# Scratch destination of the ScalarE sum-of-squares pass in the pre-MoE RMS norm, and its overlap with early routing data

A Trainium2 kernel in raw Bass, reviewed for correctness before it was run.

## The reference

~~~python
import math
import jax, jax.numpy as jnp
from jax import lax
import numpy as np
D_MODEL = 1024
BATCH = 1
SEQ = 512
DEPTH = 2
CHUNK = 64
Q_BLOCK = 128
N_MIXERS = 2
N_CONV_LAYERS = (DEPTH + 1) // 2
N_ATTN_LAYERS = DEPTH // 2
CONV_WIDTH = 31
N_HEADS = 8
HEAD_DIM = D_MODEL // N_HEADS // 2
V_DIM = 2 * HEAD_DIM
N_GROUPS = 4
EXPERTS_PER_GROUP = 8
N_EXPERTS = N_GROUPS * EXPERTS_PER_GROUP
TOP_K = 2
D_EXPERT = D_MODEL // 2
ROW_BLOCK = 256
EPS = 1e-6
kernel_name = "hybrid_conv_diffattn_hmoe"
def rms_norm(x, g):
    xf = x.astype(jnp.float32)
    y = xf * lax.rsqrt(jnp.mean(xf * xf, axis=-1, keepdims=True) + EPS)
    return (y * g.astype(jnp.float32)).astype(x.dtype)
def layer_norm(x, g, b):
    xf = x.astype(jnp.float32)
    mu = jnp.mean(xf, axis=-1, keepdims=True)
    var = jnp.mean(jnp.square(xf - mu), axis=-1, keepdims=True)
    y = (xf - mu) * lax.rsqrt(var + EPS)
    return (y * g.astype(jnp.float32) + b.astype(jnp.float32)).astype(x.dtype)
def lambda_init_fn(layer_idx):
    return 0.8 - 0.6 * math.exp(-0.3 * layer_idx)
def conformer_conv(h, w_in, b_in, dw, dw_b, ln_g, ln_b, w_out, b_out):
    u = h @ w_in + b_in
    a, g = jnp.split(u, 2, axis=-1)
    u = a * jax.nn.sigmoid(g)
    u = lax.conv_general_dilated(
        u, dw[:, None, :].astype(u.dtype), window_strides=(1,),
        padding=[(CONV_WIDTH - 1, 0)],
        dimension_numbers=("NWC", "WIO", "NWC"),
        feature_group_count=D_MODEL) + dw_b
    u = jax.nn.silu(layer_norm(u, ln_g, ln_b))
    return u @ w_out + b_out
def diff_attention(h, w_qkv, q_g, k_g, lq1, lk1, lq2, lk2, subln_g, w_o, lambda_init):
    B, S, _ = h.shape
    qkv = h @ w_qkv
    q, k, v = jnp.split(qkv, 3, axis=-1)
    q = rms_norm(q.reshape(B, S, N_HEADS, 2, HEAD_DIM), q_g) * (HEAD_DIM ** -0.5)
    k = rms_norm(k.reshape(B, S, N_HEADS, 2, HEAD_DIM), k_g)
    q = q.transpose(0, 2, 3, 1, 4)
    k = k.transpose(0, 2, 3, 1, 4)
    v = v.reshape(B, S, N_HEADS, V_DIM).transpose(0, 2, 1, 3)
    lam = (jnp.exp(jnp.sum(lq1.astype(jnp.float32) * lk1.astype(jnp.float32)))
           - jnp.exp(jnp.sum(lq2.astype(jnp.float32) * lk2.astype(jnp.float32)))
           + lambda_init)
    outs = []
    for start in range(0, S, Q_BLOCK):
        end = start + Q_BLOCK
        qb = q[:, :, :, start:end]
        kb = k[:, :, :, :end]
        vb = v[:, :, :end]
        s = jnp.einsum("bhcqd,bhckd->bhcqk", qb, kb).astype(jnp.float32)
        q_chunk = (start + jnp.arange(Q_BLOCK)) // CHUNK
        k_chunk = jnp.arange(end) // CHUNK
        mask = k_chunk[None, :] <= q_chunk[:, None]
        p = jax.nn.softmax(jnp.where(mask, s, -jnp.inf), axis=-1)
        a = p[:, :, 0] - lam * p[:, :, 1]
        outs.append(jnp.einsum("bhqk,bhkd->bhqd", a.astype(vb.dtype), vb))
    o = jnp.concatenate(outs, axis=2)
    o = rms_norm(o, subln_g) * (1.0 - lambda_init)
    o = o.transpose(0, 2, 1, 3).reshape(B, S, D_MODEL)
    return o @ w_o
def hierarchical_moe(h, w_grp, b_grp, w_exp, b_exp, w1, w3, w2):
    B, S, D = h.shape
    T = B * S
    hf = h.reshape(T, D)
    h32 = hf.astype(jnp.float32)
    grp_prob = jax.nn.softmax(h32 @ w_grp.astype(jnp.float32) + b_grp.astype(jnp.float32), axis=-1)
    grp_p, grp_idx = lax.top_k(grp_prob, 1)
    exp_logits = (h32 @ w_exp.astype(jnp.float32) + b_exp.astype(jnp.float32)
                  ).reshape(T, N_GROUPS, EXPERTS_PER_GROUP)
    sel = jnp.take_along_axis(exp_logits, grp_idx[:, :, None], axis=1)[:, 0]
    top_p, top_j = lax.top_k(jax.nn.softmax(sel, axis=-1), TOP_K)
    gates = grp_p * top_p / jnp.sum(top_p, axis=-1, keepdims=True)
    experts = grp_idx * EXPERTS_PER_GROUP + top_j
    A = T * TOP_K
    flat_e = experts.reshape(-1)
    order = jnp.argsort(flat_e)
    e_sorted = flat_e[order]
    tok_sorted = order // TOP_K
    gate_sorted = gates.reshape(-1)[order]
    counts = jnp.bincount(flat_e, length=N_EXPERTS)
    starts = jnp.cumsum(counts) - counts
    padded = (counts + ROW_BLOCK - 1) // ROW_BLOCK * ROW_BLOCK
    pad_ends = jnp.cumsum(padded)
    pad_starts = pad_ends - padded
    dest = pad_starts[e_sorted] + jnp.arange(A) - starts[e_sorted]
    n_blocks = -(-A // ROW_BLOCK) + N_EXPERTS
    row_tok = jnp.zeros((n_blocks * ROW_BLOCK,), jnp.int32).at[dest].set(tok_sorted)
    block_e = jnp.minimum(
        jnp.searchsorted(pad_ends, jnp.arange(n_blocks) * ROW_BLOCK, side="right"),
        N_EXPERTS - 1)
    xb = hf[row_tok].reshape(n_blocks, ROW_BLOCK, D)
    def expert_block(args):
        xr, e = args
        return (jax.nn.silu(xr @ w1[e]) * (xr @ w3[e])) @ w2[e]
    yb = lax.map(expert_block, (xb, block_e)).reshape(n_blocks * ROW_BLOCK, D)
    y_assign = yb[dest] * gate_sorted[:, None].astype(yb.dtype)
    out = jnp.zeros((T, D), dtype=yb.dtype).at[tok_sorted].add(y_assign)
    return out.reshape(B, S, D)
def setup_inputs(seed: int = 0) -> dict:
    key = jax.random.key(seed)
    ks = iter(jax.random.split(key, 32))
    f32 = jnp.float32
    def nrm(shape, scale):
        return jax.random.normal(next(ks), shape, f32) * scale
    def gain(shape):
        return 1.0 + nrm(shape, 0.02)
    D, NC, NA = D_MODEL, N_CONV_LAYERS, N_ATTN_LAYERS
    return {
        "x": nrm((BATCH, SEQ, D), 1.0),
        "norm1_g": gain((DEPTH, D)),
        "norm2_g": gain((DEPTH, D)),
        "conv_w_in": nrm((NC, D, 2 * D), D ** -0.5),
        "conv_b_in": nrm((NC, 2 * D), 0.02),
        "conv_dw": nrm((NC, CONV_WIDTH, D), CONV_WIDTH ** -0.5),
        "conv_dw_b": nrm((NC, D), 0.02),
        "conv_ln_g": gain((NC, D)),
        "conv_ln_b": nrm((NC, D), 0.02),
        "conv_w_out": nrm((NC, D, D), D ** -0.5),
        "conv_b_out": nrm((NC, D), 0.02),
        "attn_w_qkv": nrm((NA, D, 3 * D), D ** -0.5),
        "attn_q_g": gain((NA, HEAD_DIM)),
        "attn_k_g": gain((NA, HEAD_DIM)),
        "attn_lq1": nrm((NA, HEAD_DIM), 0.1),
        "attn_lk1": nrm((NA, HEAD_DIM), 0.1),
        "attn_lq2": nrm((NA, HEAD_DIM), 0.1),
        "attn_lk2": nrm((NA, HEAD_DIM), 0.1),
        "attn_subln_g": gain((NA, V_DIM)),
        "attn_w_o": nrm((NA, D, D), D ** -0.5),
        "moe_w_grp": nrm((DEPTH, D, N_GROUPS), D ** -0.5),
        "moe_b_grp": nrm((DEPTH, N_GROUPS), 0.01),
        "moe_w_exp": nrm((DEPTH, D, N_EXPERTS), D ** -0.5),
        "moe_b_exp": nrm((DEPTH, N_EXPERTS), 0.01),
        "moe_w1": nrm((DEPTH, N_EXPERTS, D, D_EXPERT), D ** -0.5),
        "moe_w3": nrm((DEPTH, N_EXPERTS, D, D_EXPERT), D ** -0.5),
        "moe_w2": nrm((DEPTH, N_EXPERTS, D_EXPERT, D), D_EXPERT ** -0.5),
    }
def reference(x, norm1_g, norm2_g,
              conv_w_in, conv_b_in, conv_dw, conv_dw_b, conv_ln_g, conv_ln_b, conv_w_out, conv_b_out,
              attn_w_qkv, attn_q_g, attn_k_g, attn_lq1, attn_lk1, attn_lq2, attn_lk2, attn_subln_g, attn_w_o,
              moe_w_grp, moe_b_grp, moe_w_exp, moe_b_exp, moe_w1, moe_w3, moe_w2):
    for i in range(DEPTH):
        h = rms_norm(x, norm1_g[i])
        j = i // N_MIXERS
        if i % N_MIXERS == 0:
            mix = conformer_conv(h, conv_w_in[j], conv_b_in[j], conv_dw[j], conv_dw_b[j],
                                 conv_ln_g[j], conv_ln_b[j], conv_w_out[j], conv_b_out[j])
        else:
            mix = diff_attention(h, attn_w_qkv[j], attn_q_g[j], attn_k_g[j],
                                 attn_lq1[j], attn_lk1[j], attn_lq2[j], attn_lk2[j],
                                 attn_subln_g[j], attn_w_o[j], lambda_init_fn(i))
        x = x + mix
        h = rms_norm(x, norm2_g[i])
        x = x + hierarchical_moe(h, moe_w_grp[i], moe_b_grp[i], moe_w_exp[i], moe_b_exp[i],
                                 moe_w1[i], moe_w3[i], moe_w2[i])
    return x
_drawn_inputs = setup_inputs
def setup_inputs(seed=0):
    import zlib
    import numpy as np
    out = dict(_drawn_inputs(seed))
    spreads = {}
    factors = {'attn_q_g': 4.045,
     'attn_k_g': 3.078,
     'attn_lq1': 5.234,
     'attn_subln_g': 2.832,
     'moe_b_grp': 8.0,
     'moe_b_exp': 3.95}
    for name, (base, spread) in spreads.items():
        noise = np.random.default_rng([zlib.crc32(name.encode()), seed]).standard_normal(out[name].shape)
        drawn = base * np.exp(spread * noise) if base else spread * noise
        out[name] = __import__('jax').numpy.asarray(drawn.astype(out[name].dtype))
    for name, factor in factors.items():
        out[name] = (out[name] * factor).astype(out[name].dtype)
    return out
~~~

## The kernel before

This version failed with a data race:

~~~text
RaceCondition: Single-core race (core 0)
READ(scratch) without proper synchronization with prior op WRITE(scratch) which is Activation instruction #156, but this READ is only synchronized with Activation instructions through #153.
Prior Instruction I-1457 : ACT Activation wait:S[x_done]>=4 out=[dt.float32@scratch_set+1024:[[5632, 128], [1, 1024]], dt.float32@small_set+3:[[64, 128], [1, 1]]] in=[dt.float32@x_res_set+3072:[[4096, 128], [1, 1024]], 0, 1, 0] func=ActivationFunctionType.Square  update:S[act_chain]++1
Current Instruction I-4319 :  PE Matmult wait:S[hot_first_done]>=1 out=[dt.float32@banks0_1_set:[[1024, 128], [1, 128]]] in=[dt.float32@scratch_set+1280:[[5632, 128], [1, 128]], dt.float32@area1_set:[[4096, 128], [4, 128]]] start_tensor_calc=False stop_tensor_calc=False tile_size=(128, 128) tile_position=(0, 0) 
~~~

Parts that the change does not touch are left out, as marked.

~~~python
import math
from contextlib import ExitStack
import concourse.bass as bass
from concourse import mybir
F32 = mybir.dt.float32
F16 = mybir.dt.float16
BF16 = mybir.dt.bfloat16
I32 = mybir.dt.int32
ALU = mybir.AluOpType
ACT = mybir.ActivationFunctionType
AX = mybir.AxisListType
P = 128
D = 1024
T = 512
NT = T // P
NC = D // P
EPS = 1e-6
TAPS = 31
TAP_BUFS = 3
POOL_TAPS = 12
PE_TAPS = 21
ROWS = 32
HEADS = 8
HEAD_DIM = 64
CHUNK = 64
GROUPS = 4
PER_GROUP = 8
EXPERTS = GROUPS * PER_GROUP
D_EXPERT = 512
ROUTES = GROUPS + EXPERTS
SLOTS = 64
ASSIGN = 2 * T
OVER = (ASSIGN - 1) // (SLOTS + 1)
TILES = EXPERTS + OVER
STEPS = T // SLOTS - 1
RING = 6
UNIT = 4096
BIG = 3.0e38
FAR = 2048
LAYERS = 2
MIX_UNITS = (6, 8)
MOE_UNITS = 3 * EXPERTS - 4
FIRST = (0, MIX_UNITS[0] + MOE_UNITS)
ROUTE_LOADS = 16 * (12 + 4 * LAYERS)
LAMBDA_INIT = 0.8 - 0.6 * math.exp(-0.3 * 1)
def trunk(nc, x, norm1_g, norm2_g, conv_w_in, conv_b_in, conv_dw, conv_dw_b, conv_ln_g, conv_ln_b,
# ... lines 47 to 50 left out
    def sb(name, shape, dt=F32):
        return ctx.enter_context(nc.sbuf_tensor(name, shape, dt))
    def sem(name):
        return ctx.enter_context(nc.semaphore(name))
    with ctx:
        x_res = sb("x_res", [P, NT, D])
        hT = sb("hT", [P, NC, T])
        ring = sb("ring", [P, RING, UNIT])
# ... lines 59 to 95 left out
        banks2 = [ctx.enter_context(nc.psum_tensor(f"banks{2 * i}_{2 * i + 1}", [P, 2, 512], F32)) for i in range(4)]
        bank = [banks2[i // 2][:, i % 2, :] for i in range(8)]
        xn_dram = [nc.dram_tensor(f"xn_dram{l}", [2 * T, D // 2], F32, kind="Internal").ap() for l in range(LAYERS)]
        y_dram = [nc.dram_tensor(f"y_dram{l}", [2 * ASSIGN, D // 2], F32, kind="Internal").ap() for l in range(LAYERS)]
        def small_at(a, n=1):
            return small[:, a:a + n]
        ssq, std, rstd = small_at(0, NT), small_at(4, NT), small_at(8, NT)
        eps_ready = sem("eps_ready")
        consts_ready, params_loaded, x_loaded = sem("consts_ready"), sem("params_loaded"), [sem(f"x_loaded{t}") for t in range(NT)]
# ... lines 105 to 149 left out
        def alone(eng):
            eng.sem_inc(waits_alone, 1)
        block = ctx.enter_context(nc.Block())
        def unit(n):
            return ring[:, n % RING, :]
        def loaded(eng, n):
            eng.wait_ge(unit_loaded[n % RING], 16 * (n // RING + 1))
        def cols_dram(w, c0, width=512):
            return w[:, c0:c0 + width].rearrange("(p c) n -> p c n", c=NC)
        def rows_dram(w, c0, width=512):
            return w[:, c0:c0 + width].rearrange("(c p) n -> p c n", p=P)
        def w_chunks(n):
            return unit(n).rearrange("p (c n) -> p c n", c=NC)
        xn = area1[:].rearrange("p (t f) -> p t f", t=NT)
        sq_ct = area1[:].rearrange("p (c t) -> p c t", c=NC)
        uT = area2[:].rearrange("p (c t) -> p c t", c=NC)
        chan_rows = area3[0:TAPS + 5, 0:D]
        b_wide = area2[:, 0:D]
        PAD = TAPS - 1
        u_buf = [scratch[:, b * (T + PAD):(b + 1) * (T + PAD)] for b in range(2)]
        base = 2 * (T + PAD)
        sg = [scratch[:, base + b * T:base + (b + 1) * T] for b in range(2)]
        tap = [scratch[:, base + (2 + b) * T:base + (3 + b) * T] for b in range(TAP_BUFS)]
        pacc = [scratch[:, base + (5 + b) * T:base + (6 + b) * T] for b in range(2)]
        sums = (bank[6], bank[7])
        diag = [area3[:, w * P:(w + 1) * P] for w in range(PE_TAPS)]
        ln_mu, ln_r, ln_t = (area3[:, (PE_TAPS + k) * P:(PE_TAPS + k + 1) * P] for k in range(3))
        mu_wide, r_wide = bank[6], bank[7]
        xe = [scratch[:, s * 512:(s + 1) * 512] for s in range(2)]
        xeT = [scratch[:, 1024 + s * 512:1536 + s * 512].rearrange("p (j h k) -> p j h k", j=4, h=2) for s in range(2)]
        s_sb = [scratch[:, 2048 + s * 512:2560 + s * 512] for s in range(2)]
        h_sb = [scratch[0:SLOTS, 3072 + s * 512:3584 + s * 512] for s in range(2)]
        hidT = [scratch[:, 4096 + s * 256:4352 + s * 256].rearrange("p (j k) -> p j k", j=4) for s in range(2)]
        y_sb = [scratch[:, 4608 + s * 512:5120 + s * 512] for s in range(2)]
        extra_units = (area3[:], area2[:], hT[:].rearrange("p c t -> p (c t)"), area1[:])
        r2 = lambda a, n: scratch[:, 3264 + a:3264 + a + n]
        lg = r2(0, NT * ROUTES).rearrange("p (t r) -> p t r", t=NT)
        miss = r2(832, 2 * NT).rearrange("p (t e) -> p t e", e=2)
        place = r2(832 + 2 * NT, 2 * NT).rearrange("p (t e) -> p t e", e=2)
        hot_first = scratch[:, 1280:1280 + NT * P].rearrange("p (t e s) -> p t e s", t=NT, e=2)
        first_xT = [banks2[2 * l][:].rearrange("p b (c e k) -> p (b c) e k", e=2, k=SLOTS) for l in range(LAYERS)]
        sel = r2(256, NT * EXPERTS).rearrange("p (t e) -> p t e", t=NT)
        tmp = r2(384, NT * EXPERTS).rearrange("p (t e) -> p t e", t=NT)
        picks = r2(512, 256)
        tmp2 = scratch[:, 1024:1280]
        pick = [r2(512 + 128 * k, 128).rearrange("p (t e) -> p t e", t=NT) for k in range(2)]
        both = r2(768, 64).bitcast(F16).rearrange("p (t e) -> p t e", t=NT)
        tiles_e = r2(1056, EXPERTS)
        tiles_inc = r2(1088, EXPERTS)
        tiles_base = r2(1120, EXPERTS)
        cmp = r2(1152, EXPERTS * STEPS)
        g_eq = r2(1376, NT * GROUPS).rearrange("p (t g) -> p t g", t=NT)
        g_cand = r2(1392, NT * GROUPS).rearrange("p (t g) -> p t g", t=NT)
        g_dif = r2(1408, NT * GROUPS).rearrange("p (t g) -> p t g", t=NT)
        g_exp = r2(1424, NT * GROUPS).rearrange("p (t g) -> p t g", t=NT)
        v4 = lambda k: r2(1440 + NT * k, NT)
        v8 = lambda k: r2(1504 + 2 * NT * k, 2 * NT)
        over_cmp = r2(1600, OVER * EXPERTS)
        over_e = r2(2080, OVER + 1)
        hot_slot = scratch[:, 2048:2048 + NT * P].bitcast(F16).rearrange("p (k s) -> p k s", k=2 * NT)
        hot_tile = scratch[:, 3072:3072 + NT * TILES].bitcast(F16).rearrange("p (k s) -> p k s", k=2 * NT)
        hot_token = scratch[:, 2560:2560 + NT * TILES].bitcast(F16).rearrange("p (k s) -> p k s", k=2 * NT)
        y_in = [(area1, area2)[t // 2][:, (t % 2) * 2048:(t % 2 + 1) * 2048] for t in range(NT)]
        ring3 = [area3[:, b * T:(b + 1) * T] for b in range(8)]
        qT, kT = ring3[0:2], ring3[2:4]
        vh = [r.rearrange("p (b f) -> p b f", b=NT) for r in ring3[4:6]]
        oh = [r.rearrange("p (b f) -> p b f", b=NT) for r in ring3[6:8]]
        oT = area2[:].rearrange("p (h t) -> p h t", h=HEADS)
        qk_sqb = [area1[:, c * T:(c + 1) * T] for c in range(2)]
        k_rs = area1[:, 4 * T:5 * T]
        k_std = area1[:, 2 * T:3 * T]
        p_sb = [scratch[:, b * 1024:(b + 1) * 1024].rearrange("p (c k) -> p c k", c=2) for b in range(3)]
        a_sb = [scratch[:, 3072 + b * 512:3584 + b * 512] for b in range(2)]
        aT = [scratch[:, 4096 + b * 512:4608 + b * 512] for b in range(2)]
        junk = scratch[:, 4608:5632]
        junk_moe = scratch[:, 1024:2048]
        hT_moe = [scratch[:, b:b + NC * P].rearrange("p (c t) -> p c t", c=NC) for b in (0, 2048)]
        pairs = [(h, b) for h in range(HEADS) for b in range(NT)]
        score = banks2[0]
        qk_bank = [bank[2], bank[3]]
        q_ss_bank = bank[4][:, 0:2 * NT]
        k_ss_bank = bank[0]
        v_bank, aT_bank, o_bank = bank[5], bank[6], bank[7]
        mx = scratch[:, 5120:5120 + 64].rearrange("p (i c) -> p i c", c=2)
        ps = scratch[:, 5184:5184 + 64].rearrange("p (i c) -> p i c", c=2)
        r1c = scratch[:, 5248:5248 + 32]
        o_ssq = scratch[:, 5280:5280 + 32]
        o_std = scratch[:, 5312:5312 + 32]
        mx_scaled = scratch[:, 5560:5560 + 8].rearrange("p (i c) -> p i c", c=2)
        q_std = scratch[:, 5552:5552 + 2 * NT]
        o_r = scratch[:, 5344:5344 + 32]
        o_rn = scratch[:, 5376:5376 + 32]
        o_junk = scratch[:, 5408:5408 + P]
        q_rs = [scratch[:, 5536 + 2 * NT * b:5536 + 2 * NT * (b + 1)] for b in range(2)]
        ahead = (0, 4)
        def mix_bank(l, k):
            return bank[k % 4 + 2 * l]
        logit_bank = (bank[5], bank[1])
        rank_bank = (bank[4], bank[0])
        first_pair = (banks2[0], banks2[2])
        warm_bank = bank[2]
        def attention_steps():
            for st in range(HEADS + 2):
                yield tuple(x if 0 <= x < HEADS else None for x in (st, st - 1, st - 2))
        neg_lam = small_at(12)
        lam_t = small_at(13, 4)
        N_PRE = (0, 2)
        N_MOE = (1, 3)
        @block.sync
        def _(sp):
            def mix_unit(n, src):
                sp.dma_start(w_chunks(n), src).then_inc(unit_loaded[n % RING], 16)
            def load_unit(dst, src, done):
                sp.dma_start(dst, src).then_inc(done, 16)
            def moe_weights(l, freed, meanwhile):
                n0 = FIRST[l] + MIX_UNITS[l]
                w1v = moe_w1[l].rearrange("e (p c) n -> e p (c n)", c=NC)
                w3v = moe_w3[l].rearrange("e (p c) n -> e p (c n)", c=NC)
                w2v = moe_w2[l].rearrange("e (p j) n -> e p (j n)", j=4)
                def w1_of(e):
                    return w1v[e]
                def w3_of(e):
                    return w3v[e]
                def w2_of(e):
                    return w2v[e]
                def to_ring(r, src, *free):
                    n = n0 + r
                    sp.wait_ge(*free)
                    load_unit(unit(n), src, unit_loaded[n % RING])
                def to_extra(k, src, *free):
                    sp.wait_ge(*free)
                    load_unit(extra_units[k], src, extra_loaded[k])
                up, y = main[l]["up_ready"], main[l]["y_ready"]
                to_ring(0, w1_of(0), *freed[0])
                to_ring(1, w3_of(0), *freed[1])
                to_ring(2, w1_of(1), *freed[2])
                to_ring(3, w3_of(1), *freed[3])
                to_extra(2, w1_of(3), *((glu_ready, 8), (v_ready, HEADS))[l])
                to_extra(0, w3_of(2), *((ln_done, NC), (oT_done, HEADS))[l])
                to_ring(4, w2_of(0), *freed[4])
                to_ring(5, w1_of(2), *freed[5])
                to_extra(1, w2_of(1), mix_ready, 8 * (l + 1))
                sp.wait_ge(xn_stored, 16 * NT * (l + 1))
                to_extra(3, w3_of(3), main[l]["xT_ready"], 2)
                to_ring(6, w2_of(2), up, 1)
                to_ring(7, w1_of(4), up, 1)
                to_ring(8, w3_of(4), up, 2)
                to_ring(9, w2_of(3), up, 2)
                to_ring(10, w1_of(5), y, 1)
                to_ring(11, w3_of(5), up, 3)
                with sp.Fori(1, EXPERTS // 2 - 3) as i:
# ... lines 301 to 314 left out
                def over_tile(j, freed=None):
                    e = sp.value_load(ctl[0:1, bass.ds(j + 1, 1)], min_val=0, max_val=EXPERTS - 1)
                    for k, w in enumerate((w1_of(e), w3_of(e), w2_of(e))):
                        if freed:
                            sp.wait_ge(*freed[k])
                        load_unit(unit(n0 + MOE_UNITS + 3 + k), w, over_w[l] if k < 2 else over_w2[l])
                with sp.If(n_over > 0):
                    over_tile(0, ((y, EXPERTS - 2), (y, EXPERTS - 1), (y, EXPERTS)))
# ... lines 323 to 329 left out
            for t in range(NT):
                sp.dma_start(x_res[:, t, :], x[0, t * P:(t + 1) * P, :]).then_inc(x_loaded[t], 16)
                if t == 0:
                    sp.dma_start(norm_g[:, 0, :], norm1_g[0].rearrange("(p c) -> p c", c=NC)).then_inc(gain_loaded, 16)
# ... lines 334 to 383 left out
            for t in range(NT):
                sp.wait_ge(x_done, 12 + t + 1)
                sp.dma_start(out[0, t * P:(t + 1) * P, :], x_res[:, t, :]).then_inc(out_stored, 16)
            sp.wait_ge(out_stored, 16 * NT)
        @block.gpsimd
        def _(pool):
# ... lines 390 to 424 left out
            for t in range(NT):
                pool.wait_ge(xn_done, t + 1)
                g.tensor_tensor(x_res[:, t, :], x_res[:, t, :], b_wide, ALU.add).then_inc(bias_added, 1)
            k = 0
            for ct in range(NC - 1):
# ... lines 430 to 454 left out
                def scatter(s, e, wait_at):
                    pool.wait_ge(m["y_taken"], e + 1)
                    alone(pool)
                    g.tensor_copy(at_out[:, s:s + 1], rows_out[:, bass.ds(e, 1)]).then_inc(at_copied[l], 1)
                    pool.wait_ge(at_copied[l], wait_at)
                    alone(pool)
                    g.indirect_dma_start(out=y_dram[l][:, :],
                                         out_offset=bass.IndirectOffsetOnAxis(ap=at_out[:, s:s + 1], axis=0),
                                         in_=y_sb[s], in_offset=None,
                                         bounds_check=2 * ASSIGN - 1, oob_is_err=False).then_inc(y_stored[l][s], 16)
                pool.wait_ge(logits_ready, NT * l + 3)
                for s in range(2):
                    link(g.memset(xe[s], 0.0))
                pool.wait_ge(lists_done, l + 1)
                pool.wait_ge(xn_stored, 16 * NT * (l + 1))
                def next_rows(e, s, wait_at):
                    pool.wait_ge(m["xT_ready"], e - 1)
                    gather(s, e, wait_at)
                next_rows(2, 0, 1)
                pool.wait_ge(lists2_done, l + 1)
                with pool.Fori(0, EXPERTS // 2 - 2) as i:
                    for s in range(2):
                        next_rows(i * 2 + (s + 3), 1 - s, i * 4 + (2 * s + 2))
                        scatter(s, i * 2 + s, i * 4 + (2 * s + 3))
                next_rows(EXPERTS - 1, 1, 2 * EXPERTS - 6)
                scatter(0, EXPERTS - 4, 2 * EXPERTS - 5)
                def over_gather(j):
                    g.tensor_copy(at_in[:, 0:1], rows_in[:, bass.ds(j + EXPERTS, 1)]).then_inc(at_copied_over[l], 1)
                    pool.wait_ge(at_copied_over[l], j * 2 + 1)
                    alone(pool)
                    g.indirect_dma_start(out=xe[0], out_offset=None, in_=xn_dram[l][:, :],
                                         in_offset=bass.IndirectOffsetOnAxis(ap=at_in[:, 0:1], axis=0),
                                         bounds_check=2 * T - 1, oob_is_err=False).then_inc(over_xe[l], 16)
                def over_scatter(j):
                    g.tensor_copy(at_out[:, 0:1], rows_out[:, bass.ds(j + EXPERTS, 1)]).then_inc(at_copied_over[l], 1)
                    pool.wait_ge(at_copied_over[l], j * 2 + 2)
                    pool.wait_ge(o["y_taken"], j + 1)
                    alone(pool)
                    g.indirect_dma_start(out=y_dram[l][:, :],
                                         out_offset=bass.IndirectOffsetOnAxis(ap=at_out[:, 0:1], axis=0),
                                         in_=y_sb[0], in_offset=None,
                                         bounds_check=2 * ASSIGN - 1, oob_is_err=False).then_inc(over_y[l], 16)
                    pool.wait_ge(over_y[l], j * 16 + 16)
                pool.wait_ge(ctl_done, l + 1)
                n_over = pool.value_load(ctl[0:1, 0:1], min_val=0, max_val=OVER)
                with pool.If(n_over > 0):
                    pool.wait_ge(m["xT_ready"], EXPERTS - 1)
                    over_gather(0)
                for e in range(EXPERTS - 3, EXPERTS):
                    last_scatter(e % 2, e, EXPERTS + e - 1)
                with pool.If(n_over > 0):
                    pool.wait_ge(y_stored[l][0], 16 * (EXPERTS // 2))
                    over_scatter(0)
                with pool.If(n_over > 1):
                    with pool.Fori(1, n_over) as j:
                        over_gather(j)
                        over_scatter(j)
                g.memset(step_count[:, 0:1], 0.0).then_inc(moe_over, 1)
            moe_rows(0)
            moe_rows(1)
        @block.scalar
        def _(act):
            a = nc.scalar
            linked = [0]
            def link(ins):
                linked[0] += 1
                ins.then_inc(act_chain, 1)
                act.wait_ge(act_chain, linked[0])
            act.wait_ge(eps_ready, 1)
            link(a.activation(small_at(21), eps[:], ACT.Sqrt))
            def norm_stats(n, t):
                if n == 0:
                    act.wait_ge(x_loaded[t], 16)
                else:
                    act.wait_ge(x_done, 4 * (n - 1) + t + 1)
                link(a.activation(junk_moe if n in N_MOE else junk, x_res[:, t, :], ACT.Square, accum_out=ssq[:, t:t + 1]))
                a.activation(std[:, t:t + 1], ssq[:, t:t + 1], ACT.Sqrt, bias=eps[:], scale=1.0 / D).then_inc(std_done, 1)
            def normalise(n, t):
                act.wait_ge(rstd_done, 4 * n + t + 1)
                a.activation(xn[:, t, :].rearrange("p (h q j) -> p h q j", h=2, j=4),
                             x_res[:, t, :].rearrange("p (q h j) -> p h q j", h=2, j=4), ACT.Copy,
                             scale=rstd[:, t:t + 1]).then_inc(xn_done, 1)
            for t in range(NT):
                norm_stats(N_PRE[0], t)
                normalise(N_PRE[0], t)
            def squares(ct):
                act.wait_ge(conv_done, ct + 1)
                a.activation(sq_ct[:, ct, :], uT[:, ct, :], ACT.Square).then_inc(sq_done, 1)
            act.wait_ge(chan_taken, 1)
            def gate(ct):
                act.wait_ge(glu_ready, ct + 1)
                a.activation(sg[ct % 2], bank[2 * (ct % 2) + 1][:], ACT.Sigmoid,
                             bias=chan[:, ct, TAPS + 4:TAPS + 5]).then_inc(gate_done, 1)
            def next_diag():
                w = diags[0]
                if w < PE_TAPS:
                    a.activation(diag[w], ident[:], ACT.Copy, scale=chan[:, NC - 1, w:w + 1]).then_inc(diag_done, 1)
                diags[0] += 1
            diags = [0]
            gate(0)
            for ct in range(NC - 1):
                act.wait_ge(u_done, ct + 1)
                if ct >= 2:
                    act.wait_ge(conv_done, ct - 1)
                for w in range(POOL_TAPS):
                    k = ct * (POOL_TAPS - 1) + w - 1
                    dst = pacc[ct % 2] if w == 0 else tap[k % TAP_BUFS]
                    if w >= 1 and k >= TAP_BUFS:
                        act.wait_ge(tap_added, k - TAP_BUFS + 1)
                    a.activation(dst, u_buf[ct % 2][:, w:w + T], ACT.Copy, scale=chan[:, ct, w:w + 1]).then_inc(tap_made, 1)
                    if w == (POOL_TAPS // 2 if ct < NC - 2 else 4):
                        gate(ct + 1)
                    if 1 <= ct < NC - 2 and w % 2 == 1 and w >= 3:
                        next_diag()
                    if ct == NC - 2 and w == 5:
                        squares(ct - 1)
                if 1 <= ct < NC - 2:
                    squares(ct - 1)
            for ct in (NC - 2, NC - 1):
                squares(ct)
            act.wait_ge(ln_var, 1)
            a.activation(ln_r, ln_t, ACT.Sqrt, bias=eps[:]).then_inc(ln_std, 1)
            for ct in range(NC):
                act.wait_ge(ln_x, ct + 1)
                a.activation(uT[:, ct, :], uT[:, ct, :], ACT.Silu, bias=chan[:, ct, TAPS + 2:TAPS + 3],
                             scale=chan[:, ct, TAPS + 1:TAPS + 2]).then_inc(ln_done, 1)
            def route(l):
                n = N_MOE[l]
                for t in range(NT):
                    norm_stats(n, t)
                    normalise(n, t)
                    act.wait_ge(xn_done, 4 * n + t + 1)
                    act.dma_start(xn_dram[l][2 * t * P:2 * (t + 1) * P, :].rearrange("(p h) f -> p h f", h=2),
                                  xn[:, t, :].rearrange("p (h f) -> p h f", h=2)).then_inc(xn_stored, 16)
                act.wait_ge(exp_in, 2 * l + 1)
                a.activation(g_exp, g_dif, ACT.Exp).then_inc(exp_done, 1)
                act.wait_ge(exp_in, 2 * l + 2)
                a.activation(v4(4), v4(3), ACT.Exp).then_inc(exp_done, 1)
            def silu_of(sems, s, e1):
                act.wait_ge(sems["up_ready"], e1)
                a.activation(s_sb[s][SLOTS:P, :], bank[2 + s][0:SLOTS, :], ACT.Silu).then_inc(sems["silu_done"], 1)
            def take_y(sems, s, e1):
                act.wait_ge(sems["y_ready"], e1)
                a.activation(y_sb[s], bank[6 + s][:], ACT.Copy).then_inc(sems["y_taken"], 1)
            def experts(l):
                m = main[l]
                def step(e, s, first=False):
                    silu_of(m, s, e + 1)
                    if not first:
                        act.wait_ge(y_stored[l][1 - s], e * 8 - (16 - 8 * s))
                    take_y(m, 1 - s, e)
# ... lines 606 to 638 left out
            def qk_square(h, c):
                act.wait_ge(qk_ready, 2 * h + c + 1)
                a.activation(qk_sqb[c], qk_bank[c][:], ACT.Square).then_inc(qk_sq, 1)
                if c == 0:
                    a.activation(qT[h % 2], qk_bank[0][:], ACT.Copy).then_inc(q_copied, 1)
# ... lines 644 to 648 left out
            def probabilities(i):
                h, b = pairs[i]
                W = P * (b + 1)
# ... lines 652 to 654 left out
                for c in range(2):
                    a.activation(p_sb[i % 3][:, c, 0:W], score[:, c, 0:W], ACT.Exp, bias=mx_scaled[:, i % 4, c:c + 1],
                                 scale=q_rs[h % 2][:, 2 * b + c:2 * b + c + 1],
                                 accum_out=ps[:, i, c:c + 1]).then_inc(p_done, 1)
            def o_squares(h):
                for b in range(NT):
                    i = NT * h + b
                    act.wait_ge(o_done, i + 1)
                    if i >= 1:
                        act.wait_ge(o_sq, i)
                    a.activation(o_junk, oh[h % 2][:, b, :], ACT.Square, accum_out=o_ssq[:, i:i + 1]).then_inc(o_sq, 1)
            def take_aT(i):
                b = pairs[i][1]
# ... lines 668 to 705 left out
        def _(dve):
# ... lines 707 to 715 left out
            def take_hT(n, t):
                for h in range(2):
                    dve.wait_ge(xt_ready, 8 * n + 2 * t + h + 1)
                    dst = hT_moe[t % 2][:, 4 * h:4 * h + 4, :] if n in N_MOE else hT[:, 4 * h:4 * h + 4, t * P:(t + 1) * P]
                    v.tensor_tensor(dst,
                                    bank[6 + h][:].rearrange("p (j t) -> p j t", j=4),
# ... lines 722 to 742 left out
            for ct in range(NC):
                ub = u_buf[ct % 2]
                dve.wait_ge(u_done, ct + 1)
                k0 = tap_count[0]
                taps = range(POOL_TAPS if ct < NC - 1 else PE_TAPS, TAPS)
                for k, w in enumerate(taps):
                    acc = sums[k % 2]
                    dst = uT[:, ct, :] if w == TAPS - 1 else acc
                    if ct == 0 and w >= TAPS - 2:
                        dve.wait_ge(bias_added, NT)
# ... lines 753 to 756 left out
                    if k < 2:
                        ins = v.tensor_scalar(acc, ub[:, w:w + T], chan[:, ct, w:w + 1],
                                              chan[:, ct, TAPS:TAPS + 1] if k == 0 else 0.0, ALU.mult, ALU.add)
                    else:
                        ins = v.scalar_tensor_tensor(dst, ub[:, w:w + T], chan[:, ct, w:w + 1], acc, ALU.mult, ALU.add)
                    ins.then_inc(dve_taps, 1)
# ... lines 763 to 769 left out
                if ct < NC - 1:
                    dve.wait_ge(tap_added, (ct + 1) * (POOL_TAPS - 1))
                    link(v.tensor_tensor(last, pacc[ct % 2], last, ALU.add))
                    v.tensor_tensor(uT[:, ct, :], uT[:, ct, :], last, ALU.add).then_inc(conv_done, 1)
                else:
                    link(v.tensor_tensor(uT[:, ct, :], uT[:, ct, :], last, ALU.add))
                    dve.wait_ge(pe_taps_done, 1)
# ... lines 777 to 788 left out
            def add_mix(l):
                if l == 0:
                    dve.wait_ge(bias_added, NT)
                for n in range(2):
                    for t in range(NT):
                        k = NT * n + t
                        dve.wait_ge(mix_ready, 8 * l + k + 1)
                        xs = x_res[:, t, n * 512:(n + 1) * 512]
                        ins = v.tensor_tensor(xs, xs, mix_bank(l, k)[:], ALU.add)
                        if n == 0:
                            ins.then_inc(mix_taken, 1)
                        else:
                            ins.then_inc(x_done, 1)
                            take_hT(N_MOE[l], t)
                            invert_rms(N_MOE[l], t)
                            if t == NT - 2:
                                slots(l, 0, NT - 2)
# ... lines 806 to 811 left out
            def choose(l, t):
                dve.wait_ge(logits_ready, NT * l + t + 1)
                dve.wait_ge(rstd_done, 4 * N_MOE[l] + t + 1)
                one = lambda ap: ap[:, t:t + 1]
                lg_g, lg_e = lg[:, t, 0:GROUPS], lg[:, t, GROUPS:ROUTES]
# ... lines 817 to 824 left out
                for k in range(2):
                    top = one(v4(2) if k == 0 else v4(5))
                    least = v8(0)[:, k * NT + t:k * NT + t + 1]
                    link(v.tensor_reduce(top, sel[:, t, :], AX.X, ALU.max))
# ... lines 829 to 834 left out
            def slots(l, lo, hi):
                dve.wait_ge(ranks_ready, 2 * l + (1 if hi < NT else 2))
                n = hi - lo
                ranks = rank_bank[l][:, lo * EXPERTS:hi * EXPERTS].rearrange("p (t e) -> p t e", e=EXPERTS)
# ... lines 839 to 847 left out
            def take_first(l, s):
                m = main[l]
                dve.wait_ge(m["xT_ready"], 2)
                v.tensor_tensor(xeT[s].rearrange("p j h k -> p (j h) k"), first_xT[l][:, :, s, :], gain_jh[N_MOE[l]],
                                ALU.mult).then_inc(m["xT_taken"], 1)
            def route(l):
# ... lines 854 to 899 left out
            def take_xT(l, sems, s, e1):
                n = N_MOE[l]
                dve.wait_ge(sems["xT_ready"], e1)
                v.tensor_tensor(xeT[s].rearrange("p j h k -> p (j h) k"),
# ... lines 904 to 912 left out
            for l in range(LAYERS):
                n = N_MOE[l]
                g8 = gain_sb[:, l, :]
                gain_jh[n] = g8.unsqueeze(2).to_broadcast([P, NC, SLOTS])
            def experts(l):
# ... lines 918 to 936 left out
                for t in range(NT):
                    dve.wait_ge(y_loaded[t], 16 * (l + 1))
                    for k in range(2):
                        ins = v.scalar_tensor_tensor(x_res[:, t, :], y_in[t][:, k * D:(k + 1) * D], gates[:, k, t:t + 1],
                                                     x_res[:, t, :], ALU.mult, ALU.add)
                        if k == 0:
                            link(ins)
                            if l + 1 < LAYERS and t >= 1:
                                invert_rms(N_PRE[l + 1], t - 1)
                        else:
                            ins.then_inc(x_done, 1)
                    if l + 1 < LAYERS and t >= 2:
# ... lines 949 to 961 left out
            for c in range(2):
                link(v.tensor_tensor(lam_in[:, 2 * c, :], lam_in[:, 2 * c, :], lam_in[:, 2 * c + 1, :], ALU.mult))
                ins = v.tensor_reduce(lam_t[:, c:c + 1], lam_in[:, 2 * c, :], AX.X, ALU.add)
                if c == 0:
                    link(ins)
                else:
                    ins.then_inc(lam_sum, 1)
            dve.wait_ge(lam_exp, 1)
            link(v.tensor_tensor(neg_lam, lam_t[:, 3:4], lam_t[:, 2:3], ALU.subtract))
            link(v.tensor_scalar(neg_lam, neg_lam, -LAMBDA_INIT, None, ALU.add))
            def maxima(i):
                h, b = pairs[i]
                W = P * (b + 1)
# ... lines 975 to 977 left out
            def combine(i):
                W = P * (pairs[i][1] + 1)
# ... lines 980 to 1031 left out
        def _(pe):
            mm = nc.tensor.matmul
            def transpose_xn(n, t):
                raw = n in N_MOE
                if raw:
                    pe.wait_ge(x_done, 4 * (n - 1) + t + 1)
                else:
                    pe.wait_ge(xn_done, 4 * n + t + 1)
                for h in range(2):
# ... lines 1041 to 1043 left out
                    for j in range(4):
                        src = x_res[:, t, 4 * h + j:4 * h + j + 1017:8] if raw else xn[:, t, h * 512 + j:h * 512 + j + 509:4]
                        last = nc.tensor.transpose(bank[6 + h][:, j * P:(j + 1) * P], src, ident[:])
                    last.then_inc(xt_ready, 1)
            def stay_warm(n, dst):
                for _ in range(n):
                    mm(dst[:], ident[:], x_res[:, 0, 0:512], start=True, stop=True)
            def project(dst, w, src, cols, start=True, stop=True):
                for c in range(NC):
# ... lines 1053 to 1076 left out
            def columns():
                pe.wait_ge(params_loaded, 16 * 7)
                R = TAPS + 5
# ... lines 1080 to 1083 left out
            for ct in range(NC):
                ua, ug = (0, 1) if ct < 4 else (2, 3)
                loaded(pe, ua)
                loaded(pe, ug)
# ... lines 1088 to 1108 left out
            def mix_out(l, n0, src):
# ... lines 1110 to 1119 left out
                for n in range(1 - l, 2):
                    for t in range(NT):
                        k = NT * n + t
                        dst = mix_bank(l, k)
                        if n == 1:
                            pe.wait_ge(mix_taken, NT * l + t + 1)
                        for c in range(NC - 1 if k < ahead[l] else 0, NC):
                            if k == 0:
                                pe.wait_ge(oT_done, c + 1)
                            last = mm(dst[:], src[:, c, t * P:(t + 1) * P], w_chunks(n0 + n)[:, c, :],
                                      start=c == 0, stop=c == NC - 1)
                            if n == 1 and t >= 1 and c == 1:
                                transpose_xn(N_MOE[l], t - 1)
                                if t == NT - 1:
                                    ranks(l, 0, NT - 2)
# ... lines 1135 to 1137 left out
                stay_warm(1, warm_bank)
                transpose_xn(N_MOE[l], NT - 1)
            def logits(l, t):
                if l == 0 and t == 0:
                    pe.wait_ge(route_loaded, ROUTE_LOADS)
                dst = logit_bank[l][:, t * ROUTES:(t + 1) * ROUTES]
                if t >= 1:
                    pe.wait_ge(picks_done, NT * l + t)
                pe.wait_ge(xt_taken, 8 * N_MOE[l] + 2 * t + 2)
                for c in range(NC):
                    last = mm(dst, hT_moe[t % 2][:, c, :], w_route[:, l, c, :], start=c == 0, stop=c == NC - 1)
                last.then_inc(logits_ready, 1)
            def ranks(l, lo, hi):
                pe.wait_ge(picks_done, NT * l + hi)
                for t in range(lo, hi):
                    for u in range(t + 1):
                        last = mm(rank_bank[l][:, t * EXPERTS:(t + 1) * EXPERTS], ones16[:] if u < t else before16[:], both[:, u, :],
                                  start=u == 0, stop=u == t)
                if hi == NT:
# ... lines 1157 to 1159 left out
            def first_rows(l, lo, hi):
                if lo == 0:
                    for b in range(2):
                        mm(first_pair[l][:, b, :], zero16[:], ones16[:, 0:1].to_broadcast([P, 512]), start=True, stop=False, skip_group_check=True)
                pe.wait_ge(xn_done, 4 * N_MOE[l] + hi)
                pe.wait_ge(hot_first_done, 2 * l + (1 if hi < NT else 2))
                for j in range(4):
                    for h in range(2):
                        k = 2 * j + h
                        for t in range(lo, hi):
                            last = mm(first_pair[l][:, k // 4, k % 4 * P:(k % 4 + 1) * P], xn[:, t, h * 512 + j:h * 512 + j + 509:4],
                                      hot_first[:, t].rearrange("p e s -> p (e s)"), start=False, stop=t == NT - 1,
                                      skip_group_check=True)
# ... lines 1173 to 1322 left out
            def scores(i):
                h, b = pairs[i]
                W = P * (b + 1)
# ... lines 1326 to 1427 left out
_INS = ["x", "norm1_g", "norm2_g", "conv_w_in", "conv_b_in", "conv_dw", "conv_dw_b", "conv_ln_g", "conv_ln_b",
        "conv_w_out", "conv_b_out", "attn_w_qkv", "attn_q_g", "attn_k_g", "attn_lq1", "attn_lk1", "attn_lq2", "attn_lk2",
        "attn_subln_g", "attn_w_o", "moe_w_grp", "moe_b_grp", "moe_w_exp", "moe_b_exp", "moe_w1", "moe_w3", "moe_w2"]
def kernel(**inputs):
# ... lines 1432 to 1436 left out
    for name in _INS:
        a = np.ascontiguousarray(inputs[name])
        arrays[f"in_{name}"] = a
        args.append(nc.dram_tensor(f"in_{name}", a.shape, mybir.dt.from_np(a.dtype), kind="ExternalInput").ap())
    args.append(nc.dram_tensor("out_x", (1, T, D), F32, kind="ExternalOutput").ap())
# ... lines 1442 to 1444 left out
~~~

## The change

The pre-MoE norm needs only the accumulated sum of squares, so the elementwise output of the Square activation is thrown away. That throwaway output used to go to a fixed part of `scratch`, where it met the one-hot rows `hot_first` that now become live before the last token block is normalised. The change sends it into `xn[:, t, :]`, the slice that `normalise` overwrites for the same block a few instructions later. The early routing overlap is kept and no extra memory is needed.

~~~diff
--- before.py
+++ after.py
@@ -221,9 +221,8 @@
         p_sb = [scratch[:, b * 1024:(b + 1) * 1024].rearrange("p (c k) -> p c k", c=2) for b in range(3)]
         a_sb = [scratch[:, 3072 + b * 512:3584 + b * 512] for b in range(2)]
         aT = [scratch[:, 4096 + b * 512:4608 + b * 512] for b in range(2)]
         junk = scratch[:, 4608:5632]
-        junk_moe = scratch[:, 1024:2048]
         hT_moe = [scratch[:, b:b + NC * P].rearrange("p (c t) -> p c t", c=NC) for b in (0, 2048)]
         pairs = [(h, b) for h in range(HEADS) for b in range(NT)]
         score = banks2[0]
         qk_bank = [bank[2], bank[3]]
@@ -526,9 +525,9 @@
                 if n == 0:
                     act.wait_ge(x_loaded[t], 16)
                 else:
                     act.wait_ge(x_done, 4 * (n - 1) + t + 1)
-                link(a.activation(junk_moe if n in N_MOE else junk, x_res[:, t, :], ACT.Square, accum_out=ssq[:, t:t + 1]))
+                link(a.activation(xn[:, t, :] if n in N_MOE else junk, x_res[:, t, :], ACT.Square, accum_out=ssq[:, t:t + 1]))
                 a.activation(std[:, t:t + 1], ssq[:, t:t + 1], ACT.Sqrt, bias=eps[:], scale=1.0 / D).then_inc(std_done, 1)
             def normalise(n, t):
                 act.wait_ge(rstd_done, 4 * n + t + 1)
                 a.activation(xn[:, t, :].rearrange("p (h q j) -> p h q j", h=2, j=4),
~~~

## The check

The check is the build for the chip, then a run in the instruction-level simulator with its race detector on. The run must end, and the outputs must be finite and agree with the reference within bounds. The ways it can end:

A. it passes
B. a data race: two accesses to the same memory (SBUF, PSUM or DRAM) that nothing orders, a PSUM bank conflict among them
C. a semaphore race: a wait that different increments can meet, or an increment or clear that is not ordered with a wait and can change what the wait sees
D. deadlock or hang: instructions wait on each other for ever, whether the build finds the cycle, the simulator stops, or the run times out
E. NaN or inf turns up in an output or on the way
F. wrong values: finite, but they differ from the reference by more than the check allows
G. a read of memory that was never written or still holds another tile's data, or an access out of bounds
H. the build refuses the kernel: no space, an operand or instruction that the hardware rules do not allow, or a check of the builder such as low-precision accumulation
I. the chip stops the program with an error

## The review, before the run

**The reported race.** `junk_moe` covered `scratch[1024:2048]` and `hot_first` covers `scratch[1280:1792]`. `slots(l, 0, NT - 2)` writes the first half of `hot_first` at `t == NT - 2`. ACT then squares block 3 once `x_done` reaches 4, so the old write could destroy live one-hots. After the change no ACT instruction of the MoE norm writes that range. Of the other owners nearby, `tmp2` (1024:1280), `hT_moe` (0:1024 and 2048:3072) and `xe` (0:1024) are disjoint from `hot_first`. `xeT` overlaps it, but `take_first` waits for `xT_ready` at 2.

**New destination, layer 0.** `xn[:, t, :]` is `area1[t*1024:(t+1)*1024]`. Its previous content is `sq_ct`, written by ACT and read by PE for the layer-norm sums. The Square waits `x_done >= 4*(n-1)+t+1`. DVE raises that only after `mix_ready`, which comes from PE matmuls later in program order than the `sq_ct` reads. The write now happens before `rstd_done` instead of after it, but the `x_done` edge already covers those readers.

**New destination, layer 1.** `qk_sqb` (0:1024), `k_std` (1024:1536) and `k_rs` (2048:2560) lie in `area1`. They are attention temporaries of ACT, PE and DVE. The output projection follows them, and `add_mix(1)` raises `x_done` from 9 to 12 only after it. The layer-0 users of `area1` (`xn` store, `w3_of(3)`, `y_in`) precede the `N_PRE[1]` normalise, which already rewrote the buffer.

**Readers of the new `xn`.** The MoE transposes have `raw` true and read `x_res`, so they never see the squares. The store to `xn_dram` follows `act.wait_ge(xn_done, 4 * n + t + 1)`. `first_rows` waits `xn_done >= 4*N_MOE[l] + hi`: 6 and 8 in layer 0, 14 and 16 in layer 1. While PE reads blocks 0 and 1, ACT writes blocks 2 and 3, which are disjoint slices. The later weight load into `area1` waits for all `xn_stored` and for `xT_ready` at 2.

**Same-engine order.** `link` makes ACT wait for the Square before the Sqrt reads `ssq`. `normalise` therefore overwrites a finished write, and covers all 1024 columns. No semaphore count changes.

**Shape and numerics.** Output and input are both [128, 1024] fp32. Only `accum_out` is used, so the values are unchanged. The visible code has no other use of `junk_moe`; one left elsewhere would stop the build.

**What the earlier stop hid.** The simulator had stopped at the first `hot_first` matmul of layer 0, so the rest of the split routing is unproven.
- `hot_first_done` and `ranks_ready` are awaited at 2l+1 and 2l+2, which fits two `slots` and two `ranks` calls per layer.
- The zeroing matmuls in `first_rows` stand before its waits. In layer 0 they hit banks 0 and 1, which held mix k = 4 and 5. The transpose of block 2 already waited `x_done >= 3`.
- In layer 1 they hit banks 4 and 5, which held mix k = 6 and 7, so `x_done >= 12` is needed. `transpose_xn(N_MOE[l], NT - 1)` waits exactly that. The order is safe if `first_rows` is called after it; the call site is not shown.
- The zero start, then `start=False` over both halves, suits the bank-wide clear of written bits that the Trainium skill's PSUM page describes. A start per column group between the halves would lose partial sums.
- `ranks(l, 2, 4)` writes the bank that DVE read in `slots(l, 0, 2)`. It waits for all four `picks_done`, and `choose` for block 3 follows that read on DVE.

The place that deserves the least trust is the layer-1 zeroing of banks 4 and 5, together with the unshown second half of `slots` and `first_rows`. The edit itself closes on every visible line.

Chances: A 78%, B 11%, C 1%, D 2%, E 1%, F 4%, G 1%, H 1%, I 1%.

Forecast: A.

## The result

The version passed the check. It also gave the right result on a Trainium2 chip.

## Why

**What the earlier try decides.** The version before stopped with a race on `scratch`. The write was a Square with `x_res_set+3072`, `small_set+3` and `wait:S[x_done]>=4`, so it was the layer-0 MoE norm of block 3. The read was a matmul with moving operand `scratch_set+1280`, weights at offset 0 of `area1_set` and output at offset 0 of `banks0_1_set`. In `first_rows` that is j = 0, h = 0, t = 0.

The Square covered `scratch[1024:2048]`, and `hot_first` is `scratch[1280:1792]`. PE waited for `hot_first_done`, and for `xn_done` at 4*1+2 = 6, which only reaches the normalise of block 1. Nothing ordered it with the Square of block 3.

The overlap also endangered the data. DVE calls `slots(l, 0, NT - 2)` in the trip t = 2 and raises `x_done` for block 3 in the next trip. If the one-hots are written in `slots`, whose body is partly left out, the discarded squares could land on live one-hots. The change only moves that output, and the version then passes.

**Why `xn[:, t, :]` is free.** It is `area1[t*1024:(t+1)*1024]`. While PE reads blocks 0 and 1 in the first `first_rows`, ACT may be writing blocks 2 and 3, which are other columns. The second call waits for `xn_done` at 8 in layer 0 and 16 in layer 1, after all four Squares and normalises. A destination of `xn[:, 0, :]` for every block would have been a small slip with large effect: the Square of block 3 would cover normalised rows that PE and the store to `xn_dram` may still need.

**Earlier users of `area1`.** The first write to each slice moves from after `rstd_done` to after `x_done`. In layer 0 the old content is `sq_ct`. DVE raises `x_done` after `dve.wait_ge(mix_ready, 8 * l + k + 1)`, and the mix matmuls come after the layer-norm sums. In layer 1 the old content is what is left of the pre-attention `xn`, with `qk_sqb`, `k_std` and `k_rs` over parts of it. Their readers feed the heads, and the `n == 1` half of the output projection, which leads to `x_done` 9 to 12, comes after PE's wait for `oT_done` at 8.

**Nobody reads the squares.** `transpose_xn` has `raw = n in N_MOE` and takes `x_res`. The store follows `act.wait_ge(xn_done, 4 * n + t + 1)`. Within ACT, `link` waits for the Square before the Sqrt, and `normalise` waits for `rstd_done` and rewrites all 1024 columns. Only `accum_out` survives, so the numbers stay the same.

**Reuse of `area1` afterwards.** `w3_of(3)` is loaded there only after `sp.wait_ge(xn_stored, 16 * NT * (l + 1))` and `xT_ready` at 2.

**What the earlier stop had hidden.** The rest of the split routing also passed. The zeroing matmuls stand before the waits in `first_rows`. In layer 1 they write banks 4 and 5, which held mix k = 6 and 7, so they need `x_done` at 12. `transpose_xn(N_MOE[l], NT - 1)` waits for exactly that value, which orders them if `first_rows` is called later.

After the zero start, both halves accumulate with `start=False`. A start on a column group in the second half would clear the written bits of the whole bank, and a sum begun in the first half could be overwritten by its next matmul. The Trainium skill's page "PSUM — Partial Sum Buffer" states this rule. That variant was not run.

**Not settled.** The call sites of `first_rows` and parts of `slots` and `ranks` are left out, so their order is inferred from the pass. Whether the drawn inputs take the `n_over` branches is not shown, nor is any timing.

## On a chip

A simulator pass leaves open whether the accumulation over the split `first_rows` holds on silicon, where, by the Trainium skill's page "PSUM — Partial Sum Buffer", a mistake with the written bits gives wrong numbers and no error. Here the chip run gave the right result, which answers that for the inputs run; no run with other inputs is shown.

## The review in hindsight

The forecast was right. The deciding step was the slice argument: "While PE reads blocks 0 and 1, ACT writes blocks 2 and 3, which are disjoint slices." It matches the reported pair, since the failing matmul read block 0 and the failing Square belonged to block 3.

The second useful step was to see that the write to `xn` moves earlier: "The write now happens before `rstd_done` instead of after it, but the `x_done` edge already covers those readers." A change of destination can also change when a buffer is first written, and the review checked the old content of `area1` in both layers against the new, earlier edge.

It also saw that the earlier stop came at the first matmul on `hot_first`, so a removed race did not prove the rest. Its doubt about banks 4 and 5 in layer 1 was worked out to `x_done` 12 and left open only where the call site is left out. No real flaw appears.

## What to carry to other kernels

When a throwaway output moves to another buffer, list the last readers and writers of the new place and check them against the wait in front of the new writer, which may start earlier than the buffer's usual writer. A slice that the same engine fully rewrites later for the same block is a candidate home for junk; check that its old content is dead at the earlier write, that nothing reads it in between, and that the rewrite is ordered after the junk write. When a race report stopped the run, check what lies behind that stop as well.
